# A change to a kernel

A Trainium2 kernel in raw Bass. Each change is traced through the code before it is run; then its result is given, and at the end why.

## The inputs

From the reference program:

~~~python
D_MODEL = 1024
BATCH = 1
SEQ = 256
DEPTH = 1
D_MIX = D_MODEL
HEAD_DIM = 64
MLSTM_HEADS = (D_MIX // 2) // HEAD_DIM
MOBA_HEADS = (D_MIX // 2) // HEAD_DIM
MLSTM_WIDTH = MLSTM_HEADS * HEAD_DIM
MOBA_WIDTH = MOBA_HEADS * HEAD_DIM
MLSTM_CHUNK = 128
CONV_WIDTH = 4
MOBA_BLOCK = 256
MOBA_TOPK = 3
MOBA_Q_CHUNK = 64
N_EXPERTS = 32
TOP_K = 4
D_FF = D_MODEL
SWIGLU_LIMIT = 7.0
SWIGLU_ALPHA = 1.702
PLE_DIM = 256
RMS_EPS = 1e-6
PROJ_COLS = 4 * MLSTM_WIDTH + 2 * MLSTM_HEADS + 3 * MOBA_WIDTH
kernel_name = "hymba_mlstm_moba_moe_block"
_drawn_inputs = setup_inputs
def setup_inputs(seed: int = 0) -> dict:
    key = jax.random.key(seed)
    ks = jax.random.split(key, 24)
    L = DEPTH
    def nrm(k, shape, scale):
        return jax.random.normal(k, shape, jnp.float32) * scale
    return {
        "x": nrm(ks[0], (BATCH, SEQ, D_MODEL), 1.0),
        "p": nrm(ks[1], (DEPTH, BATCH, SEQ, PLE_DIM), 1.0),
        "mix_norm_g": 1.0 + nrm(ks[2], (L, D_MODEL), 0.02),
        "w_in": nrm(ks[3], (L, D_MODEL, PROJ_COLS), D_MODEL ** -0.5),
        "conv_w": nrm(ks[4], (L, CONV_WIDTH, 2 * MLSTM_WIDTH), CONV_WIDTH ** -0.5),
        "conv_b": nrm(ks[5], (L, 2 * MLSTM_WIDTH), 0.02),
        "igate_b": nrm(ks[6], (L, MLSTM_HEADS), 0.1),
        "fgate_b": jnp.linspace(3.0, 6.0, MLSTM_HEADS, dtype=jnp.float32) + nrm(ks[7], (L, MLSTM_HEADS), 0.1),
        "mlstm_head_g": 1.0 + nrm(ks[8], (L, MLSTM_HEADS, HEAD_DIM), 0.02),
        "q_norm_g": 1.0 + nrm(ks[9], (L, HEAD_DIM), 0.02),
        "k_norm_g": 1.0 + nrm(ks[10], (L, HEAD_DIM), 0.02),
        "w_out": nrm(ks[11], (L, D_MIX, D_MODEL), D_MIX ** -0.5),
        "ffn_norm_g": 1.0 + nrm(ks[12], (L, D_MODEL), 0.02),
        "w_router": nrm(ks[13], (L, D_MODEL, N_EXPERTS), D_MODEL ** -0.5),
        "b_router": nrm(ks[14], (L, N_EXPERTS), 0.01),
        "w_gate_up": nrm(ks[15], (L, N_EXPERTS, D_MODEL, 2 * D_FF), D_MODEL ** -0.5),
        "b_gate_up": nrm(ks[16], (L, N_EXPERTS, 2 * D_FF), 0.02),
        "w_down": nrm(ks[17], (L, N_EXPERTS, D_FF, D_MODEL), D_FF ** -0.5),
        "b_down": nrm(ks[18], (L, N_EXPERTS, D_MODEL), 0.02),
        "ple_norm_g": 1.0 + nrm(ks[19], (L, D_MODEL), 0.02),
        "w_ple_gate": nrm(ks[20], (L, D_MODEL, D_MODEL), D_MODEL ** -0.5),
        "w_ple_proj": nrm(ks[21], (L, PLE_DIM, D_MODEL), PLE_DIM ** -0.5),
    }
def setup_inputs(seed=0):
    import zlib
    import numpy as np
    out = dict(_drawn_inputs(seed))
    spreads = {}
    factors = {'igate_b': 64.0,
     'q_norm_g': 4.822,
     'b_gate_up': 5.928,
     'b_down': 6.833,
     'ple_norm_g': 46.166}
    for name, (base, spread) in spreads.items():
        noise = np.random.default_rng([zlib.crc32(name.encode()), seed]).standard_normal(out[name].shape)
        drawn = base * np.exp(spread * noise) if base else spread * noise
        out[name] = __import__('jax').numpy.asarray(drawn.astype(out[name].dtype))
    for name, factor in factors.items():
        out[name] = (out[name] * factor).astype(out[name].dtype)
    return out
~~~

## The kernel

This version passes the check below. Parts that the changes do not touch are left out, as marked.

~~~python
from contextlib import ExitStack
import concourse.bass as bass
from concourse import mybir
F32 = mybir.dt.float32
I32 = mybir.dt.int32
U32 = mybir.dt.uint32
ALU = mybir.AluOpType
ACT = mybir.ActivationFunctionType
AX = mybir.AxisListType
P = 128
EPS = 1e-6
LIMIT = 7.0
# ... lines 13 to 17 left out
def hybrid_layer(nc, x, p, mix_norm_g, w_in, conv_w, conv_b, igate_b, fgate_b, mlstm_head_g, q_norm_g,
                 k_norm_g, w_out, ffn_norm_g, w_router, b_router, w_gate_up, b_gate_up, w_down, b_down,
                 ple_norm_g, w_ple_gate, w_ple_proj, out):
    S, D = x.shape[1:]
# ... lines 22 to 24 left out
    K = D // P
    TT = S // P
    W = H * DH
    CONV = conv_w.shape[1]
    PAIRS = E // 2
    NB = 512
    HALVES = D // NB
    IG = 4 * W
    MB = IG + 2 * H
    SECTIONS = [MB, MB + W, MB + 2 * W, 0, W, 2 * W, 3 * W]
# ... lines 35 to 51 left out
    TRI = P + S
    ROWS = 10
    QUADS = TT * HALVES
    ROUNDS = PAIRS + 1
    assert S == 2 * P and D == 2 * NB and W == NB and 2 * DH == P and PLE == 2 * P and E == 32
# ... lines 57 to 74 left out
    with ctx:
        def sb(name, shape, dt=F32):
            return ctx.enter_context(nc.sbuf_tensor(name, shape, dt))
        def sem(name):
            return ctx.enter_context(nc.semaphore(name))
        hu = ctx.enter_context(nc.psum_tensor("hu", [P, 4, NB], F32))
        po = ctx.enter_context(nc.psum_tensor("po", [P, 2, NB], F32))
        aux = ctx.enter_context(nc.psum_tensor("aux", [P, 2, NB], F32))
        ring = sb("ring", [P, RING, 4096])
        ident = sb("ident", [P, P])
        iota_e = sb("iota_e", [P, E])
# ... lines 86 to 91 stand in the diff
        sel_part = sb("sel_part", [P, E])
        eps_t = sb("eps_t", [P, 1])
        bias = sb("bias", [P, D])
        xt = sb("xt", [P, TT, D])
        big1 = sb("big1", [P, TT * D])
        pt_in = sb("pt_in", [P, TT, PLE])
        num_xg = sb("num_xg", [P, TT * H * (DH + 1) + K * P])
        early = sb("early", [P, 3 * 2 * TRI + 5 * S])
        stat = sb("stat", [P, 64])
        acol = sb("acol", [P, TT, H])
        emc = sb("emc", [P, TT, H])
        negmax = sb("negmax", [P, 2, 2])
        psum_ = sb("psum_", [P, 2, 2])
        lg = sb("lg", [P, TT, E])
        top = sb("top", [P, TT, 8])
        topi = sb("topi", [P, TT, 8], U32)
        topf = sb("topf", [P, TT, 8])
        mask = sb("mask", [P, TT, E])
        gates = sb("gates", [P, TT, E])
        posm = sb("posm", [P, TT, E + 2])
        cnt = sb("cnt", [P, 8])
        npass_i = sb("npass_i", [1, 1], I32)
# ... lines 114 to 122 left out
        tri, before, ones, dist, small = (const(n) for n in (P, P, P, TRI, 256))
        VX = TT * H * (DH + 1)
        hT = ring[:, 6, 0:K * S].rearrange("p (k s) -> p k s", k=K)
        big3 = ring[:, 6, K * S:2 * K * S]
        vx = ring[:, 7, 0:VX].rearrange("p (t h d) -> p t h d", t=TT, h=H)
        vb = ring[:, 7, VX:VX + TT * W].rearrange("p (t n) -> p t n", t=TT)
        og = ring[:, 7, VX + TT * W:VX + 2 * TT * W].rearrange("p (t n) -> p t n", t=TT)
        mixT = ring[:, 8, 0:K * S].rearrange("p (k s) -> p k s", k=K)
        big2 = ring[:, 8, K * S:2 * K * S]
        num = num_xg[:, 0:VX].rearrange("p (t h d) -> p t h d", t=TT, h=H)
        w_if = ring[:, 7, VX:VX + K * 32].rearrange("p (k c) -> p k c", k=K)
        gpart = num_xg[:, 0:S]
# ... lines 135 to 140 stand in the diff
        bqT = big3.rearrange("p (k s) -> p k s", k=K)
        normed = ring[:, 8, 0:K * S].rearrange("p (i n) -> p i n", n=NB)
        xs = big1[:].rearrange("p (t d) -> p t d", t=TT)
        h2 = xs
        hm = xs
        expo, dmat, smat = (early[:, i * 2 * TRI:(i + 1) * 2 * TRI].rearrange("p (a b) -> p a b", a=2) for i in range(3))
# ... lines 147 to 152 stand in the diff
        gatesT = early[64:64 + E, 5 * S:6 * S]
        junk = early[:, 1536:1536 + NB]
        lpart = early[:, 2048:2048 + S]
        eq = early[:, 2304:2304 + S].rearrange("p (t e k) -> p t e k", t=TT, e=E)
        glu = early[:, 1536:1536 + NB]
        lin = early[:, 2048:2048 + NB]
        sig = early[:, 2560:2560 + NB]
        actT = early[:, 3072:3072 + NB].rearrange("p (f s) -> p f s", s=P)
        out_s = num_xg[:, 0:2 * NB].rearrange("p (e n) -> p e n", e=2)
        pT = pt_in[:].rearrange("p t n -> p (t n)").rearrange("p (k s) -> p k s", s=S)
        lin2 = ring[:, X3_SLOT, 0:TT * D].rearrange("p (t d) -> p t d", t=TT)
        y_junk = early[:, 2560:2560 + NB]
        x3T = ring[:, X3_SLOT, TT * D:TT * D + K * S].rearrange("p (k s) -> p k s", k=K)
        const_ready = sem("const_ready")
        zero_ready = sem("zero_ready")
# ... lines 168 to 173 stand in the diff
        ring_full = [sem(f"ring_full{i}") for i in range(RING)]
        chunk_done = sem("chunk_done")
        job_ps = sem("job_ps")
        gpart_ps = sem("gpart_ps")
        gpart_ready = sem("gpart_ready")
        ss_ready = sem("ss_ready")
# ... lines 180 to 189 left out
        lpart_ready = sem("lpart_ready")
        logit_ps = sem("logit_ps")
        route = sem("route")
        mask_ready = sem("mask_ready")
        negtop_ready = sem("negtop_ready")
        gates_ready = sem("gates_ready")
# ... lines 196 to 202 stand in the diff
        gate_ps = sem("gate_ps")
        gate_step = sem("gate_step")
        gate_act = sem("gate_act")
        gcol_ps = sem("gcol_ps")
        acol_ready = sem("acol_ready")
        emc_ready = sem("emc_ready")
# ... lines 209 to 275 left out
        w_in_k = w_in[0].rearrange("(k p) n -> p k n", p=P)
# ... lines 277 to 284 left out
        def slot(n, width, parts):
            return ring[:, PRE_SLOT[n], 0:parts * width].rearrange("p (k n) -> p k n", n=width)
        def wait_chunk(eng, n):
            eng.wait_ge(ring_full[PRE_SLOT[n]], 16 * PRE_SLOT[:n + 1].count(PRE_SLOT[n]))
# ... lines 289 to 321 left out
        QUAD_BANKS = [hu[:, 2, :], hu[:, 3, :], po[:, 0, :], po[:, 1, :]]
        X3_BANKS = [po[:, 1, :], hu[:, 0, :], hu[:, 2, :], hu[:, 3, :]]
        LAST_BANKS = [aux[:, 0, :], aux[:, 1, :], hu[:, 1, :], po[:, 0, :]]
        def quad(buf, q):
            return buf[:, q // HALVES, (q % HALVES) * NB:(q % HALVES + 1) * NB]
        negm_d = nc.dram_tensor("negm_scratch", (H, S), F32).ap()
        block = ctx.enter_context(nc.Block())
        @block.sync
        def _(sp):
            for tt in range(TT):
                sp.dma_start(xt[:, tt, :], x_src[:, tt, :]).then_inc(x_loaded[tt], 16)
            def load(n, dst, src):
# ... lines 334 to 340 stand in the diff
                load(n, slot(n, NB, K), w_in_k[:, :, SECTIONS[n]:SECTIONS[n] + NB])
                if n == 5:
                    sp.dma_start(pt_in[:], p_src).then_inc(late_loaded, 16)
                    sp.dma_start(g_head[:], mlstm_head_g[0].rearrange("h d -> (h d)")
                                 .rearrange("(o n) -> o n", o=1).to_broadcast([P, W])).then_inc(late_loaded, 16)
                    sp.dma_start(g_perm[:], ffn_norm_g[0].rearrange("(q k) -> q k", k=K)).then_inc(late_loaded, 16)
                    sp.dma_start(brb[:], b_router.to_broadcast([P, E])).then_inc(late_loaded, 16)
            load(CHUNK_WO_B, slot(CHUNK_WO_B, D, 4), w_out_k[:, 4:8, :])
            sp.dma_start(w_r[:], w_router[0].rearrange("(k p) e -> p k e", p=P)).then_inc(wr_loaded, 16)
            for j in range(2):
                sp.dma_start(bias[32 * j:32 * j + E, :], b_gate_up[0][:, j * D:(j + 1) * D]).then_inc(late_loaded, 16)
            sp.dma_start(bias[64:64 + E, :], b_down[0]).then_inc(late_loaded, 16)
            sp.wait_ge(negm_stored, 16)
            sp.dma_start(negbc.rearrange("p h s -> p (h s)"), negm_d.rearrange("h s -> (h s)").rearrange("(o n) -> o n", o=1)
                         .to_broadcast([P, H * S])).then_inc(negbc_loaded, 16)
            load(CHUNK_WO_A, slot(CHUNK_WO_A, D, 4), w_out_k[:, 0:4, :])
            def load_position(m):
                dst = ring[:, SLOT_OF[m], :]
                full = ring_full[SLOT_OF[m]]
                if AT[m] is None:
                    sp.dma_start(w_pp, w_pp_k).then_inc(full, 16)
# ... lines 362 to 365 left out
                if m in HALVED:
                    sp.dma_start(dst[:, 0:2 * D], src[:, 0:2 * D]).then_inc(half_loaded, 16)
                else:
                    sp.dma_start(dst, src).then_inc(full, 16)
            def load_second_half(m):
# ... lines 371 to 373 left out
                sp.dma_start(ring[:, SLOT_OF[m], 2 * D:4 * D], src[:, 2 * D:4 * D]).then_inc(ring_full[SLOT_OF[m]], 16)
            def refill(ps, m):
                if m == RING:
                    sp.wait_ge(half_done, ps + 1)
                else:
                    wait_released(sp, ps, occupant(m))
                load_position(m)
                if m == RING:
                    wait_released(sp, ps, occupant(m))
# ... lines 383 to 385 left out
            for m in range(RING):
                if m == 6:
                    sp.wait_ge(hm_ready, 2)
                elif m == 8:
                    sp.wait_ge(lpart_ps, TT)
                elif m == 9:
                    sp.wait_ge(pos_ps, TT)
                else:
                    sp.wait_ge(chunk_done, FREED[m])
# ... lines 395 to 397 left out
            sp.wait_ge(npass_ready, 1)
            npass = sp.value_load(npass_i[0:1, 0:1], min_val=1, max_val=S // SLOTS)
            with sp.If(npass > 1):
                with sp.Fori(1, npass) as ps:
                    for m in range(RING):
                        wait_released(sp, ps - 1, max(i for i in range(POSITIONS) if SLOT_OF[i] == SLOT_OF[m]))
# ... lines 404 to 406 left out
            for c in range(2):
                wait_released(sp, npass - 1, occupant(POSITIONS + c))
                sp.dma_start(final_slot(c, D, 4), w_pg_k[:, 4 * c:4 * c + 4, :]).then_inc(ring_full[SLOT_OF[POSITIONS + c]], 16)
            for q in range(QUADS):
                sp.wait_ge(fin_step, 2 * q + 2)
                sp.dma_start(quad(out_dst, q), quad(xs, q)).then_inc(stored, 16)
            sp.wait_ge(stored, 16 * TT * HALVES)
        @block.gpsimd
        def _(pool):
            g = nc.gpsimd
            g.memset(eps_t[:], EPS).then_inc(const_ready, 1)
            g.memset(rows, 0.0).then_inc(zero_ready, 1)
            g.memset(w_if, 0.0).then_inc(zero_ready, 1)
            g.memset(ident[:], 0.0).then_inc(zero_ready, 1)
            g.memset(sel_part[:], 0.0).then_inc(zero_ready, 1)
            pool.wait_ge(zero_ready, 4)
            g.affine_select(out=ident[:], in_=ident[:], compare_op=ALU.not_equal, fill=1.0, base=0,
                            pattern=[[-1, P]], channel_multiplier=1).then_inc(const_ready, 1)
            pool.wait_ge(const_ready, 2)
            for j in range(4):
                d = sel_part[32 * j:32 * j + 32, :]
                g.affine_select(out=d, in_=d, compare_op=ALU.not_equal, fill=1.0, base=0,
                                pattern=[[-1, E]], channel_multiplier=1).then_inc(const_ready, 1)
            pool.wait_ge(const_ready, 6)
            g.memset(zrow[:], 0.0).then_inc(const_ready, 1)
# ... lines 432 to 438 left out
            g.affine_select(out=dist[:, 0:P], in_=dist[:, 0:P], compare_op=ALU.is_ge, fill=MASKED, base=0,
                            pattern=[[-1, P]], channel_multiplier=1).then_inc(const_ready, 1)
            g.affine_select(out=dist[:, P:TRI], in_=dist[:, P:TRI], compare_op=ALU.is_ge, fill=MASKED, base=P,
                            pattern=[[-1, S]], channel_multiplier=1).then_inc(const_ready, 1)
            g.affine_select(out=tri[:], in_=tri[:], compare_op=ALU.is_ge, fill=0.0, base=0,
                            pattern=[[1, P]], channel_multiplier=-1).then_inc(const_ready, 1)
            g.affine_select(out=before[:], in_=before[:], compare_op=ALU.is_gt, fill=0.0, base=0,
                            pattern=[[1, P]], channel_multiplier=-1).then_inc(const_ready, 1)
            g.memset(ones[:], 1.0).then_inc(const_ready, 1)
            g.memset(vx[:, :, :, DH:DH + 1], 1.0).then_inc(const_ready, 1)
            g.iota(iota_e[:], pattern=[[1, E]], base=0, channel_multiplier=0,
                   allow_small_or_imprecise_dtypes=True).then_inc(const_ready, 1)
            g.iota(iota_s[:], pattern=[[1, SLOTS]], base=1, channel_multiplier=0,
                   allow_small_or_imprecise_dtypes=True).then_inc(const_ready, 1)
            def mask_decay(h):
                pool.wait_ge(dmat_ready, h + 1)
                d = decays[:, h % 4, :].rearrange("p (b s) -> p b s", b=3)[:, 0:3:2, :]
                g.tensor_tensor(d, d, tri[:].rearrange("p (o s) -> p o s", o=1).to_broadcast([P, 2, P]),
                                ALU.mult).then_inc(dmask_ready, 1)
            def head_squares(grp):
                pool.wait_ge(post_step, POST * grp + 4)
                c = grp * S
                g.tensor_tensor(hm[:, :, W + c:W + c + S], hm[:, :, c:c + S], hm[:, :, c:c + S], ALU.mult)\
                 .then_inc(post_sq, 1)
            def output_gain(tt):
                pool.wait_ge(og_ready, tt + 1)
                g.tensor_tensor(og[:, tt, :], og[:, tt, :], g_head[:], ALU.mult).then_inc(ogg_ready, 1)
# ... lines 466 to 475 left out
            pool.wait_ge(cols_ready, 1)
            g.tensor_tensor(w_r[:], w_r[:], cols[:, :, 9:10].to_broadcast([P, K, E]), ALU.mult).then_inc(wr_ready, 1)
        @block.tensor
        def _(pe):
            mm = nc.tensor.matmul
            tr = nc.tensor.transpose
# ... lines 482 to 492 left out
            def job(j):
# ... lines 494 to 499 left out
                if j < J_QK or j >= J_V:
                    tt = j % 2
                    for k in range(K):
                        last = mm(bank, hT[:, k, tt * P:(tt + 1) * P], slot(n, NB, K)[:, k, :],
                                  start=(k == 0), stop=(k == K - 1))
                else:
                    ct = (j - J_QK) % 4
                    for k in range(K):
                        last = mm(bank[:, 0:S], slot(n, NB, K)[:, k, ct * P:(ct + 1) * P], hT[:, k, :],
                                  start=(k == 0), stop=(k == K - 1))
                done_job(j, last)
            def w_out_part(q, ks):
                tt, b = divmod(q, HALVES)
                for k in ks:
                    n = CHUNK_WO_B if k >= 4 else CHUNK_WO_A
                    last = mm(hu[:, q, :], mixT[:, k, tt * P:(tt + 1) * P], slot(n, D, 4)[:, k % 4, b * NB:(b + 1) * NB],
# ... lines 516 to 533 stand in the diff
            pe.wait_ge(hT_act, 8)
            pe.wait_ge(hT_dve, 2)
            for k in range(K):
                c = 32 * (k % 4)
# ... lines 538 to 550 stand in the diff
            def norm_transposes(i):
                pe.wait_ge(normed_ready, i + 1)
                if i >= 2:
# ... lines 554 to 559 stand in the diff
            for j in range(1, 5):
                job(j)
                norm_transposes(j - 1)
                if j == 1:
                    for c, src in enumerate((arow, negmt)):
                        for tt in range(TT):
                            last = tr(hu[:, 2 + c, tt * H:(tt + 1) * H], src[:, tt * P:(tt + 1) * P], ident[0:H, 0:H])
                    last.then_inc(gcol_ps, 1)
            job(5)
            def head_rows(h):
                return slice(DH * (h % 2), DH * (h % 2) + DH)
            def moba_scores(i):
                if i == 0:
# ... lines 573 to 575 left out
                for tt, (lo, hi) in enumerate(((0, P), (P, TRI))):
                    for h in (2 * i, 2 * i + 1):
                        r = head_rows(h)
                        q, k = bqT[r, h // 2, :], bqT[r, 4 + h // 2, :]
                        last = mm(po[:, h % 2, lo:hi], q[:, tt * P:(tt + 1) * P], k[:, 0:hi - lo], start=True, stop=True)
                last.then_inc(bscore_ps, 1)
            def moba_transposes(h):
# ... lines 583 to 588 left out
                for b in range(3):
                    last = tr((aux[:, 0, :] if h % 2 else hu[:, 2, :])[:, b * P:(b + 1) * P],
                              smat[:, h % 2, b * P:(b + 1) * P], ident[:])
                last.then_inc(pnT_ps, 1)
            def moba_values(i):
# ... lines 594 to 598 left out
                bank = aux[:, 1, :] if i % 2 else hu[:, 3, :]
                for tt, (lo, hi) in enumerate(((0, S), (S, TRI))):
                    for h in (2 * i, 2 * i + 1):
                        last = mm(bank[head_rows(h), tt * P:S], vb[:, tt, h * DH:(h + 1) * DH], dmat[:, h % 2, lo:hi],
# ... lines 603 to 614 left out
            def mlstm_scores(i):
                pe.wait_ge(qk_ready, K)
                if i == 0:
                    pe.wait_ge(const_ready, CONSTS)
# ... lines 619 to 627 left out
            def mlstm_num(h):
# ... lines 629 to 639 left out
                mm(bank[:, n:2 * n], s[:, S:TRI], vx[:, 1, h, :], start=False, stop=True).then_inc(num_ps, 1)
# ... lines 641 to 678 left out
            for k in range(PLE // P):
                for tt in range(TT):
                    last = tr(aux[:, 1, k * S + tt * P:k * S + tt * P + P], pt_in[:, tt, k * P:(k + 1) * P], ident[:])
# ... lines 682 to 686 left out
            def quad_transposes(q, bank):
                for j in range(4):
                    last = tr(bank[:, j * P:(j + 1) * P], quad(xt, q)[:, j * P:(j + 1) * P], ident[:])
                last.then_inc(xq_ps, 1)
            def logit_parts(tt):
                pe.wait_ge(xq_ready, HALVES * (tt + 1))
                for k in range(K):
                    c = 32 * (k % 4)
                    last = mm(aux[c:c + E, tt, 0:P], w_r[:, k, :], x2T[:, k, tt * P:(tt + 1) * P], start=(k < 4),
                              stop=(k >= 4), skip_group_check=True)
                last.then_inc(lpart_ps, 1)
            def logits(tt):
                pe.wait_ge(lpart_ready, tt + 1)
                mm(aux[:, tt, P:P + E], lpart[:, tt * P:(tt + 1) * P], sel_part[:], start=True, stop=True).then_inc(logit_ps, 1)
            def gather_part(tt, c, first):
                for k in range(4 * c, 4 * c + 4):
                    last = mm(hu[:, 2 + c, (k % 4) * P:(k % 4 + 1) * P], h2[:, tt, k * P:(k + 1) * P],
# ... lines 704 to 706 left out
            def counts(tt):
                pe.wait_ge(mask_ready, tt + 1)
                if tt == 0:
                    pe.wait_ge(hmT_ready, 2)
                    mm(po[:, 0, 0:E], before[:], mask[:, 0, :], start=True, stop=True).then_inc(pos_ps, 1)
                    for b in range(2):
                        mm(po[:, 1, b * E:(b + 1) * E], ones[:], mask[:, 0, :], start=(b == 0), stop=False, skip_group_check=True)
                else:
                    for b in range(2):
                        last = mm(po[:, 1, b * E:(b + 1) * E], (ones if b else before)[:], mask[:, 1, :], start=False, stop=True,
# ... lines 717 to 730 left out
            quad_transposes(2, hu[:, 2, :])
            w_out_part(3, range(2, 4)).then_inc(chunk_done, 1)
            counts(0)
            pe.wait_ge(y_done, 4)
            quad_transposes(3, hu[:, 3, :])
            pe.wait_ge(pT_ready, 1)
# ... lines 737 to 748 stand in the diff
                for k in range(4 * c, 4 * c + 4):
                    for tt in range(TT):
                        last = mm(bank[:, (k % 4) * P:(k % 4 + 1) * P], h2[:, tt, k * P:(k + 1) * P],
                                  onehot[:, tt, :, :].rearrange("p e s -> p (e s)"), start=(tt == 0), stop=(tt == TT - 1))
                last.then_inc(xg_ps, 1)
            def scatter_expert(q, e, bank):
                tt, n = divmod(q, HALVES)
                r = slice(n * SLOTS, (n + 1) * SLOTS)
                return mm(bank, ghotT[r, e, tt * P:(tt + 1) * P], out_s[r, e, :], start=(e == 0), stop=(e == 1))
            def scatter(tt):
                for e in range(2):
                    for n in range(HALVES):
                        last = scatter_expert(HALVES * tt + n, e, aux[:, n, :])
                last.then_inc(scatter_ps, 1)
            def ple(q):
                tt, n = divmod(q, HALVES)
                for k in range(PLE // P):
                    last = mm(aux[:, n, :], pT[:, k, tt * P:(tt + 1) * P], w_pp[:, k, n * NB:(n + 1) * NB],
                              start=(k == 0), stop=(k == PLE // P - 1))
                last.then_inc(ple_ps, 1)
            def expert_rows(part, expert):
                return sel_part[32 * part:32 * part + E, expert:expert + 1].to_broadcast([E, SLOTS])
            def up_bias(e, expert):
                for b in range(2):
                    for n in range(HALVES):
                        mm(hu[n * SLOTS:(n + 1) * SLOTS, 2 * e + b, :], expert_rows(b, expert),
                           bias[32 * b:32 * b + E, n * NB:(n + 1) * NB], start=False, stop=False, skip_group_check=True)
            def up_block(e, w, k):
                for b in range(2):
                    for n in range(HALVES):
                        o = k % 2 * 2 * D + b * D + n * NB
                        last = mm(hu[n * SLOTS:(n + 1) * SLOTS, 2 * e + b, :], xg[:, k, e * SLOTS:(e + 1) * SLOTS],
                                  w[:, o:o + NB], start=(k == 0), stop=(k == K - 1), skip_group_check=True)
                return last
            def act_transposes():
                for f in range(4):
                    last = tr(po[:, 1, f * P:(f + 1) * P], glu[:, f:NB:4], ident[:])
                last.then_inc(actT_ps, 1)
            def gate_rows():
                for tt in range(TT):
                    last = mm(aux[64:64 + E, 0, tt * P:(tt + 1) * P], gates[:, tt, :], ident[:], start=True, stop=True)
                last.then_inc(gatesT_ps, 1)
            def bias_y(tt):
                for n in range(HALVES):
                    last = mm(aux[:, n, :], gatesT[:, tt * P:(tt + 1) * P], bias[64:64 + E, n * NB:(n + 1) * NB],
                              start=True, stop=True)
                last.then_inc(scatter_ps, 1)
            def down_rows(h, w, bank, fs):
                for f in fs:
                    for n in range(HALVES):
                        o = f * D + n * NB
                        last = mm(bank[n * SLOTS:(n + 1) * SLOTS, :], actT[:, f, h * SLOTS:(h + 1) * SLOTS], w[:, o:o + NB],
# ... lines 801 to 804 left out
            with pe.Fori(0, npass) as ps:
                for pair in range(PAIRS):
# ... lines 807 to 864 left out
                    if pair < PAIRS - 1:
# ... lines 866 to 891 left out
                        for c in range(2):
                            gather_half(c, aux[:, c, :])
# ... lines 894 to 926 left out
            for q in range(QUADS):
                tt, n = divmod(q, HALVES)
                for k in range(K):
                    if q == 0 and k % 4 == 0:
                        wait_final_chunk(pe, npass, k // 4)
                    if n == 0 and k == 0:
                        pe.wait_ge(hT_act, 12 + 4 * tt)
                    if n == 0 and k == 4:
                        pe.wait_ge(hT_dve, 6 + 4 * tt)
                    last = mm(LAST_BANKS[q], x3T[:, k, tt * P:(tt + 1) * P],
                              final_slot(k // 4, D, 4)[:, k % 4, n * NB:(n + 1) * NB],
                              start=(k == 0), stop=(k == K - 1))
                last.then_inc(fin_ps, 1)
        @block.vector
        def _(dve):
            v = nc.vector
            def rstd(i):
                dve.wait_ge(root_ready, i + 1)
# ... lines 945 to 963 stand in the diff
                v.tensor_reduce(ss, xs[:, i % 2, 0:W].rearrange("p (h d) -> p h d", h=H), AX.X, ALU.add).then_inc(nstat, 1)
                dve.wait_ge(nroot, i + 1)
                v.reciprocal(small[:, 3 * H:4 * H], small[:, 2 * H:3 * H]).then_inc(nstat, 1)
                dve.wait_ge(nstat, 2 * i + 2)
                if i >= 2:
                    dve.wait_ge(normT_ps, i - 1)
                v.tensor_tensor(normed[:, i % 2, :].rearrange("p (h d) -> p h d", h=H),
                                hu[:, i % 2, :].rearrange("p (h d) -> p h d", h=H),
                                small[:, 3 * H:4 * H].rearrange("p (h o) -> p h o", o=1).to_broadcast([P, H, DH]),
                                ALU.mult).then_inc(normed_ready, 1)
            def normed_transposed(i):
                dve.wait_ge(normT_ps, i + 1)
                j, tt = 4 * (i // 2), i % 2
                v.tensor_scalar(bqT[:, j:j + 4, tt * P:(tt + 1) * P],
                                aux[:, i % 2, :].rearrange("p (j t) -> p j t", j=4),
                                cols[:, 0, 7 + i // 2:8 + i // 2], DH ** -0.5 if i < 2 else 1.0,
                                ALU.mult, ALU.mult).then_inc(bqT_ready, 1)
            normed_half(0)
            dve.wait_ge(gate_ps, 1)
            dve.wait_ge(const_ready, 7)
# ... lines 984 to 988 left out
            gate(v.tensor_scalar(fpre, aux[0:H, 0, S:2 * S], fg_bias[:, 0:1], None, ALU.add))
            gate(v.tensor_scalar(fneg, fpre, -1.0, None, ALU.mult))
# ... lines 991 to 995 left out
            gate(v.scalar_tensor_tensor(out=arow[:], in0=aux[0:H, 0, 0:S], scalar=ig_bias[:, 0:1], in1=blog,
                                        op0=ALU.add, op1=ALU.subtract))
            gate(v.tensor_tensor_scan(mrow[:], zrow[:], arow[:], 0.0, ALU.add, ALU.max))
            gate(v.tensor_scalar(negm[:], mrow[:], -1.0, None, ALU.mult))
            gate(v.scalar_tensor_tensor(out=negmt[:], in0=mrow[:], scalar=-1.0, in1=blog,
                                        op0=ALU.mult, op1=ALU.subtract))
# ... lines 1002 to 1009 left out
            def moba_max(h):
# ... lines 1011 to 1013 left out
                v.scalar_tensor_tensor(out=b, in0=dist[:], scalar=slope, in1=po[:, h % 2, 0:TRI],
                                       op0=ALU.mult, op1=ALU.add).then_inc(bias_ready, 1)
# ... lines 1016 to 1018 left out
            dve.wait_ge(const_ready, CONSTS)
            def normalised(h):
# ... lines 1021 to 1024 left out
                for tt, (lo, hi) in enumerate(((0, P), (P, TRI))):
                    v.tensor_scalar(smat[:, h % 2, lo:hi], smat[:, h % 2, lo:hi], inv[:, tt:tt + 1], None,
                                    ALU.mult).then_inc(pn_ready, 1)
            def convolved(h):
# ... lines 1029 to 1032 left out
                for back in range(1, CONV):
                    dve.wait_ge(conv_step, CONV * h + back)
                    v.scalar_tensor_tensor(out=qkT[:, h, back:S], in0=src[:, 0:S - back],
                                           scalar=cols[:, h, 5 - back:6 - back], in1=qkT[:, h, back:S],
                                           op0=ALU.mult, op1=ALU.add).then_inc(conv_step, 1)
# ... lines 1038 to 1047 left out
            def residual(q):
# ... lines 1049 to 1052 left out
                v.tensor_tensor(quad(xt, q), quad(xt, q), hu[:, q, :], ALU.add).then_inc(y_done, 1)
# ... lines 1054 to 1058 left out
            def mlstm_output(grp):
# ... lines 1060 to 1081 left out
                v.tensor_tensor(h3, h3, g3, ALU.mult).then_inc(hm_ready, 1)
# ... lines 1083 to 1088 left out
            def tile_rstd(tt):
                dve.wait_ge(ss_ready, TT + HALVES * (tt + 1))
                c = 24 + 2 * tt
                v.tensor_tensor(stat[:, 2 + tt:3 + tt], stat[:, c:c + 1], stat[:, c + 1:c + 2], ALU.add).then_inc(sum_ready, 1)
                rstd(TT + tt)
            def route_tile(tt):
# ... lines 1095 to 1106 left out
                v.tensor_scalar(stat[:, 32 + tt:33 + tt], top[:, tt, 0:1], -1.0, None, ALU.mult).then_inc(negtop_ready, 1)
# ... lines 1108 to 1124 left out
            def weighted_scores(h):
# ... lines 1126 to 1129 left out
                v.scalar_tensor_tensor(out=smat[:, h % 2, :], in0=po[:, h % 2, 0:TRI], scalar=DH ** -0.5,
                                       in1=decays[:, h % 4, :], op0=ALU.mult, op1=ALU.mult).then_inc(smat_ready, 1)
# ... lines 1132 to 1165 left out
            def gathered(count, banks):
                for c in range(2):
                    dve.wait_ge(xg_ps, count + (c + 1))
                    v.tensor_tensor(xg[:, 4 * c:4 * c + 4, :], banks[:, c, :].rearrange("p (k s) -> p k s", k=4),
                                    g_perm[:, 4 * c:4 * c + 4].rearrange("p (k o) -> p k o", o=1).to_broadcast([P, 4, P]),
                                    ALU.mult).then_inc(xg_ready, 1)
# ... lines 1172 to 1180 left out
            def add_y(tt, banks):
                for n in range(HALVES):
                    q = tt * HALVES + n
                    v.tensor_tensor(quad(xt, q), quad(xt, q), banks[q], ALU.add).then_inc(y_done, 1)
            dve.wait_ge(npass_ready, 1)
            npass = dve.value_load(npass_i[0:1, 0:1], min_val=1, max_val=S // SLOTS)
            with dve.Fori(0, npass) as ps:
                for pair in range(PAIRS):
                    pairs = ps * PAIRS
                    experts = ps * (2 * PAIRS)
                    def activation(e):
                        n = 2 * pair + e
                        wait_part(dve, ps, pair, 0, e, 3)
                        if e:
                            dve.wait_ge(actT_ps, experts + n)
                        v.tensor_scalar(glu, hu[:, 2 * e, :], LIMIT, None, ALU.min).then_inc(glu_ready, 1)
                        v.tensor_scalar(lin, hu[:, 2 * e + 1, :], LIMIT, -LIMIT, ALU.min, ALU.max).then_inc(lin_ready, 1)
                        dve.wait_ge(sig_ready, experts + (n + 1))
                        v.tensor_tensor(glu, glu, sig, ALU.mult).then_inc(gated_ready, 1)
                        dve.wait_ge(lin_ready, experts + (n + 1))
                        dve.wait_ge(gated_ready, experts + (n + 1))
                        v.scalar_tensor_tensor(out=glu, in0=lin, scalar=1.0, in1=glu,
                                               op0=ALU.add, op1=ALU.mult).then_inc(act_ready, 1)
# ... lines 1204 to 1208 left out
                    for tt in range(TT):
                        last = v.tensor_tensor(ghot[:, tt, :, :, :],
                                               onehot[:, tt, :, :].rearrange("p e (r s) -> p e r s", r=1).to_broadcast([P, 2, 2, SLOTS]),
                                               gates[:, tt, 2 * pair:2 * pair + 2].rearrange("p (e r s) -> p e r s", r=1, s=1)
                                               .to_broadcast([P, 2, 2, SLOTS]), ALU.mult)
# ... lines 1214 to 1219 left out
                    for tt in range(TT):
                        dve.wait_ge(scatter_ps, ps * (TT * ROUNDS) + (pair * TT + tt + 1))
                        add_y(tt, [aux[:, 0, :], aux[:, 1, :]] * TT)
# ... lines 1223 to 1229 left out
                    gathered(ps * (2 * PAIRS) + (2 * pair + 2), hu[:, 2:4, :] if pair == PAIRS - 1 else aux)
# ... lines 1231 to 1237 left out
            def quad_columns(q):
                dve.wait_ge(xq_ps, QUADS + q + 1)
                for j in range(4):
                    k = 4 * (q % HALVES) + j
                    v.tensor_scalar(x3T[:, k, q // HALVES * P:(q // HALVES + 1) * P], X3_BANKS[q][:, j * P:(j + 1) * P],
                                    cols[:, k, 1:2], None, ALU.mult).then_inc(hT_dve, 1)
            for tt in range(TT):
                quad_columns(2 * tt + 1)
            for tt in range(TT):
                dve.wait_ge(ss_ready, 3 * TT + HALVES * (tt + 1))
                c = 28 + 2 * tt
                v.tensor_tensor(stat[:, 4 + tt:5 + tt], stat[:, c:c + 1], stat[:, c + 1:c + 2], ALU.add).then_inc(sum_ready, 1)
                rstd(2 * TT + tt)
            for q in range(QUADS):
# ... lines 1252 to 1254 left out
                v.tensor_tensor(quad(xs, q), quad(lin2, q), quad(ple_s, q), ALU.mult).then_inc(fin_step, 1)
                dve.wait_ge(fin_step, 2 * q + 1)
                v.tensor_tensor(quad(xs, q), quad(xs, q), quad(xt, q), ALU.add).then_inc(fin_step, 1)
        @block.scalar
        def _(act):
            a = nc.scalar
            def root(i, src, wait):
# ... lines 1262 to 1273 stand in the diff
            for r, g in ((7, q_norm_g), (8, k_norm_g)):
                for c in range(2):
                    act.dma_start(rows[r:r + 1, c * DH:(c + 1) * DH], g).then_inc(rows_loaded, 16)
            act.dma_start(rows[9:10, :], ffn_norm_g).then_inc(rows_loaded, 16)
            for tt in range(TT):
                act.wait_ge(x_loaded[tt], 16)
# ... lines 1280 to 1291 stand in the diff
                if i >= 2:
                    act.wait_ge(nstat, 2 * (i - 2) + 1)
                a.activation(xs[:, i % 2, 0:W], hu[:, i % 2, :], ACT.Square).then_inc(sq_ready, 1)
                act.wait_ge(nstat, 2 * i + 1)
                a.activation(small[:, 2 * H:3 * H], small[:, 0:H], ACT.Sqrt, scale=1.0 / DH, bias=eps_t[:]).then_inc(nroot, 1)
                if i == 0:
# ... lines 1298 to 1314 left out
            def moba_pair(i):
                act.wait_ge(bo_ps, i + 1)
                a.copy(mixT[:, 4 + i, :], (aux[:, 1, :] if i % 2 else hu[:, 3, :])[:, 0:S]).then_inc(bo_ready, 1)
            def probabilities_transposed(h):
# ... lines 1319 to 1321 left out
                a.copy(dmat[:, h % 2, :], (aux[:, 0, :] if h % 2 else hu[:, 2, :])[:, 0:TRI]).then_inc(pnT_ready, 1)
# ... lines 1323 to 1334 left out
            act.wait_ge(const_ready, CONSTS)
# ... lines 1336 to 1341 left out
            def numerator(h):
                act.wait_ge(num_ps, h + 1)
                a.copy(num[:, :, h, :], aux[:, h % 2, 0:2 * (DH + 1)].rearrange("p (t d) -> p t d", t=TT)).then_inc(num_ready, 1)
# ... lines 1345 to 1347 left out
            def head_roots(grp):
                act.wait_ge(post_step, POST * grp + 5)
                a.activation(small[:, 88:96], small[:, 80:88], ACT.Sqrt, scale=1.0 / DH, bias=eps_t[:]).then_inc(post_act, 1)
# ... lines 1351 to 1377 left out
            a.copy(pT.rearrange("p k s -> p (k s)"), aux[:, 1, :]).then_inc(pT_ready, 1)
            def quad_squares(q, col, buf):
                act.wait_ge(ss_ready, TT + col - 24)
                a.activation(buf, quad(xt, q), ACT.Square, accum_out=stat[:, col:col + 1]).then_inc(ss_ready, 1)
            def quad_columns_x2(q):
                act.wait_ge(xq_ps, q + 1)
                tt, n = divmod(q, HALVES)
                a.copy(x2T[:, 4 * n:4 * n + 4, tt * P:(tt + 1) * P], hu[:, q, :].rearrange("p (j t) -> p j t", j=4))\
                 .then_inc(xq_ready, 1)
            def logit_rows(tt):
                act.wait_ge(lpart_ps, tt + 1)
                a.copy(lpart[:, tt * P:(tt + 1) * P], aux[:, tt, 0:P]).then_inc(lpart_ready, 1)
# ... lines 1390 to 1396 stand in the diff
            x2_squares(0)
            quad_columns_x2(0)
            x2_squares(1)
            root(TT, stat[:, 2:3], True)
            quad_columns_x2(1)
            logit_rows(0)
# ... lines 1403 to 1407 left out
            root(TT + 1, stat[:, 3:4], True)
            logit_rows(1)
            tile_h2(1)
            for tt in range(TT):
                act.wait_ge(negtop_ready, tt + 1)
                a.activation(gates[:, tt, :], lg[:, tt, :], ACT.Exp, bias=stat[:, 32 + tt:33 + tt]).then_inc(route_exp, 1)
            act.wait_ge(npass_ready, 1)
            npass = act.value_load(npass_i[0:1, 0:1], min_val=1, max_val=S // SLOTS)
            with act.Fori(0, npass) as ps:
                for pair in range(PAIRS):
                    pairs = ps * PAIRS
                    experts = ps * (2 * PAIRS)
                    def sigmoid(e):
                        act.wait_ge(glu_ready, experts + (2 * pair + e + 1))
                        a.activation(sig, glu, ACT.Sigmoid, scale=ALPHA).then_inc(sig_ready, 1)
# ... lines 1423 to 1428 left out
                    def ple_quad(q):
                        act.wait_ge(ple_ps, ps * QUADS + (q + 1))
                        a.copy(quad(ple_s, q), aux[:, q % HALVES, :]).then_inc(ple_ready, 1)
# ... lines 1432 to 1435 left out
                    if pair == 0:
                        act.wait_ge(gatesT_ps, ps + 1)
                        a.copy(gatesT, aux[64:64 + E, 0, 0:S]).then_inc(gatesT_ready, 1)
# ... lines 1439 to 1454 left out
            def quad_columns_x3(tt):
                q = 2 * tt
                act.wait_ge(xq_ps, QUADS + q + 1)
                for j in range(4):
                    a.activation(x3T[:, j, tt * P:(tt + 1) * P], X3_BANKS[q][:, j * P:(j + 1) * P], ACT.Copy,
                                 scale=cols[:, j, 1:2]).then_inc(hT_act, 1)
# ... lines 1461 to 1471 left out
            for q in range(QUADS):
# ... lines 1473 to 1475 left out
                a.activation(quad(lin2, q), LAST_BANKS[q], ACT.Sigmoid,
                             scale=stat[:, 16 + 2 * TT + tt:17 + 2 * TT + tt]).then_inc(fin_sig, 1)
# ... lines 1478 to 1494 left out
~~~

## The check

Each version is built for the chip and then run in the instruction-level simulator with its race detector on. The run must end, and the outputs must be finite and agree with the reference within bounds. A version can fail by a data race, a semaphore race, a deadlock, NaN or inf, wrong values, a read of memory that it has not written, or a refusal by the build. The simulator fills memory that was never written with NaN and refuses most reads of bytes that still belong to an earlier tile.

## Change 1, to the kernel above

~~~diff
--- before.py
+++ after.py
@@ -86,6 +86,7 @@
         iota_s = sb("iota_s", [P, SLOTS])
         cols = sb("cols", [P, K, ROWS])
         g_perm = sb("g_perm", [P, K])
+        g_mix = sb("g_mix", [P, K])
         brb = sb("brb", [P, E])
         ig_bias = sb("ig_bias", [H, 1])
         fg_bias = sb("fg_bias", [H, 1])
@@ -135,6 +136,7 @@
         w_pp = ring[:, SLOT_OF[PLE_AT], 0:PLE // P * D].rearrange("p (k n) -> p k n", n=D)
         ple_s = ring[:, SLOT_OF[PLE_AT], PLE // P * D:PLE // P * D + TT * D].rearrange("p (t d) -> p t d", t=TT)
         rows = big3[0:ROWS, 0:D]
+        mix_row = big3[32:33, 0:D]
         fpre, fneg, fln, blog = (big3[0:H, D + i * S:D + (i + 1) * S] for i in range(4))
         qkT = big2.rearrange("p (k s) -> p k s", k=K)
         x2T = qkT
@@ -147,6 +149,7 @@
         decays = early[:, 0:2 * 2 * TRI].rearrange("p (a b) -> p a b", a=4)
         arow, mrow, negm, negmt, zrow = (early[0:H, 6 * TRI + i * S:6 * TRI + (i + 1) * S] for i in range(5))
         xg = num_xg[:, VX:VX + K * P].rearrange("p (k s) -> p k s", k=K)
+        diag = early[:, 0:TT * P].rearrange("p (t q) -> p t q", t=TT)
         onehot = early[:, 0:S].rearrange("p (t e s) -> p t e s", t=TT, e=2)
         ghot = early[:, S:3 * S].rearrange("p (t e r s) -> p t e r s", t=TT, e=2, r=2)
         ghotT = early[:, 3 * S:5 * S].rearrange("p (e t) -> p e t", e=2)
@@ -168,6 +171,10 @@
         x_loaded = [sem(f"x_loaded{t}") for t in range(TT)]
         wr_loaded = sem("wr_loaded")
         rows_loaded = sem("rows_loaded")
+        mix_loaded = sem("mix_loaded")
+        first_loaded = sem("first_loaded")
+        mix_ps = sem("mix_ps")
+        mix_ready = sem("mix_ready")
         small_loaded = sem("small_loaded")
         late_loaded = sem("late_loaded")
         wo_ps = sem("wo_ps")
@@ -196,7 +203,8 @@
         pos_ps = sem("pos_ps")
         cols_ps = sem("cols_ps")
         cols_ready = sem("cols_ready")
-        xs_ready = sem("xs_ready")
+        diag_ready = sem("diag_ready")
+        h2_ready = sem("h2_ready")
         xT_ps = sem("xT_ps")
         hT_act = sem("hT_act")
         hT_dve = sem("hT_dve")
@@ -334,7 +342,8 @@
                 if n >= 6:
                     sp.wait_ge(chunk_done, n - 6 + 1)
                 sp.dma_start(dst, src).then_inc(ring_full[PRE_SLOT[n]], 16)
-            load(0, slot(0, NB, K), w_in_k[:, :, SECTIONS[0]:SECTIONS[0] + NB])
+            sp.dma_start(slot(0, NB, K)[:, 0:4, :], w_in_k[:, 0:4, SECTIONS[0]:SECTIONS[0] + NB]).then_inc(first_loaded, 16)
+            load(0, slot(0, NB, K)[:, 4:K, :], w_in_k[:, 4:K, SECTIONS[0]:SECTIONS[0] + NB])
             sp.wait_ge(zero_ready, 2)
             sp.dma_start(w_if[:, :, 0:2 * H], w_in_k[:, :, IG:IG + 2 * H]).then_inc(small_loaded, 16)
             for n in range(1, len(SECTIONS)):
@@ -516,18 +525,20 @@
                               start=(k == 4), stop=(k == 3))
                 return last
             pe.wait_ge(const_ready, 2)
-            pe.wait_ge(rows_loaded, 16 * 9)
+            pe.wait_ge(mix_loaded, 16)
             for k in range(K):
-                last = tr(aux[:, 0, k * ROWS:(k + 1) * ROWS], rows[:, k * P:(k + 1) * P], ident[0:ROWS, 0:ROWS])
-            last.then_inc(cols_ps, 1)
+                last = tr(aux[:, 0, k:k + 1], mix_row[:, k * P:(k + 1) * P], ident[32:33, 32:33])
+            last.then_inc(mix_ps, 1)
             for tt in range(TT):
-                pe.wait_ge(xs_ready, tt + 1)
+                pe.wait_ge(x_loaded[tt], 16)
+                pe.wait_ge(diag_ready, tt + 1)
                 for k in range(K):
-                    last = tr(QUAD_BANKS[2 * tt + k // 4][:, (k % 4) * P:(k % 4 + 1) * P], xs[:, tt, k * P:(k + 1) * P], ident[:])
+                    last = mm(QUAD_BANKS[2 * tt + k // 4][:, (k % 4) * P:(k % 4 + 1) * P], xt[:, tt, k * P:(k + 1) * P],
+                              diag[:, tt, :], start=True, stop=True)
                     if k % 4 == 3:
                         last.then_inc(xT_ps, 1)
-            wait_chunk(pe, 0)
-            pe.wait_ge(hT_act, 4)
+            pe.wait_ge(first_loaded, 16)
+            pe.wait_ge(hT_dve, 1)
             for k in range(4):
                 mm(hu[:, 0, :], hT[:, k, 0:P], slot(0, NB, K)[:, k, :], start=(k == 0), stop=False, skip_group_check=True)
             pe.wait_ge(small_loaded, 16 * 3)
@@ -538,13 +549,18 @@
                 last = mm(aux[c:c + 32, 1, 0:S], w_if[:, k, :], hT[:, k, :], start=(k < 4), stop=(k >= 4),
                           skip_group_check=True)
             last.then_inc(gpart_ps, 1)
+            pe.wait_ge(rows_loaded, 16 * 8)
+            for k in range(K):
+                last = tr(aux[:, 1, S + k * ROWS:S + (k + 1) * ROWS], rows[:, k * P:(k + 1) * P], ident[0:ROWS, 0:ROWS])
+            last.then_inc(cols_ps, 1)
+            wait_chunk(pe, 0)
             for k in range(4, K):
                 last = mm(hu[:, 0, :], hT[:, k, 0:P], slot(0, NB, K)[:, k, :], start=False, stop=(k == K - 1),
                           skip_group_check=True)
             done_job(0, last)
             pe.wait_ge(gpart_ready, 1)
             pe.wait_ge(const_ready, 6)
-            pe.wait_ge(cols_ready, 1)
+            pe.wait_ge(mix_ready, 1)
             for gi in range(2):
                 last = mm(aux[0:H, 0, gi * S:(gi + 1) * S], sel_part[:, gi * H:(gi + 1) * H], gpart, start=True, stop=True)
             last.then_inc(gate_ps, 1)
@@ -554,6 +570,8 @@
                     pe.wait_ge(bqT_ready, i - 1)
                 elif i == 0:
                     pe.wait_ge(gate_step, GATE_STEPS)
+                else:
+                    pe.wait_ge(cols_ready, 1)
                 for j in range(4):
                     last = tr(aux[:, i % 2, j * P:(j + 1) * P], normed[:, i % 2, j * P:(j + 1) * P], ident[:])
                 last.then_inc(normT_ps, 1)
@@ -737,12 +755,12 @@
             logit_parts(1)
             logits(1)
             pe.wait_ge(onehot_ready, 1)
-            pe.wait_ge(xs_ready, TT + 1)
+            pe.wait_ge(h2_ready, 1)
             for c in range(2):
                 gather_part(0, c, True)
             counts(1)
             pe.wait_ge(onehot_ready, 2)
-            pe.wait_ge(xs_ready, 2 * TT)
+            pe.wait_ge(h2_ready, TT)
             for c in range(2):
                 gather_part(1, c, False).then_inc(xg_ps, 1)
             def gather_half(c, bank):
@@ -945,19 +963,23 @@
                 v.reciprocal(stat[:, 16 + i:17 + i], stat[:, 8 + i:9 + i]).then_inc(rstd_ready, 1)
                 dve.wait_ge(rstd_ready, i + 1)
                 return stat[:, 16 + i:17 + i]
+            dve.wait_ge(const_ready, 2)
             for tt in range(TT):
                 r = rstd(tt)
-                v.tensor_scalar(xs[:, tt, :], xt[:, tt, :], r, None, ALU.mult).then_inc(xs_ready, 1)
+                v.tensor_scalar(diag[:, tt, :], ident[:], r, None, ALU.mult).then_inc(diag_ready, 1)
                 if tt == 0:
-                    dve.wait_ge(cols_ps, 1)
-                    v.tensor_copy(cols[:].rearrange("p k r -> p (k r)"), aux[:, 0, 0:K * ROWS]).then_inc(cols_ready, 1)
-            dve.wait_ge(cols_ready, 1)
+                    dve.wait_ge(mix_ps, 1)
+                    v.tensor_copy(g_mix[:], aux[:, 0, 0:K]).then_inc(mix_ready, 1)
+            dve.wait_ge(mix_ready, 1)
             for tt in range(TT):
-                dve.wait_ge(xT_ps, 2 * tt + 2)
-                v.tensor_tensor(hT[:, 4:K, tt * P:(tt + 1) * P], QUAD_BANKS[2 * tt + 1].rearrange("p (k t) -> p k t", k=4),
-                                cols[:, 4:K, 0:1].to_broadcast([P, 4, P]), ALU.mult).then_inc(hT_dve, 1)
+                dve.wait_ge(xT_ps, 2 * tt + 1)
+                v.tensor_tensor(hT[:, 0:4, tt * P:(tt + 1) * P], QUAD_BANKS[2 * tt].rearrange("p (k t) -> p k t", k=4),
+                                g_mix[:, 0:4].rearrange("p (k o) -> p k o", o=1).to_broadcast([P, 4, P]), ALU.mult).then_inc(hT_dve, 1)
             dve.wait_ge(gpart_ps, 1)
             v.tensor_copy(gpart, aux[:, 1, 0:S]).then_inc(gpart_ready, 1)
+            dve.wait_ge(cols_ps, 1)
+            v.tensor_copy(cols[:].rearrange("p k r -> p (k r)"), aux[:, 1, S:S + K * ROWS]).then_inc(cols_ready, 1)
+            dve.wait_ge(cols_ready, 1)
             def normed_half(i):
                 ss = small[:, 0:H]
                 dve.wait_ge(sq_ready, i + 1)
@@ -1262,12 +1284,12 @@
                 if wait:
                     act.wait_ge(sum_ready, i - 1)
                 a.activation(stat[:, 8 + i:9 + i], src, ACT.Sqrt, scale=1.0 / D, bias=eps_t[:]).then_inc(root_ready, 1)
+            act.dma_start(mix_row, mix_norm_g).then_inc(mix_loaded, 16)
             act.dma_start(ig_bias[:], igate_b.rearrange("o h -> h o")).then_inc(small_loaded, 16)
             act.dma_start(fg_bias[:], fgate_b.rearrange("o h -> h o")).then_inc(small_loaded, 16)
             act.wait_ge(const_ready, 1)
             a.activation(emc[:, 0, 0:1], eps_t[:], ACT.Sqrt).then_inc(root_warm, 1)
             act.wait_ge(zero_ready, 1)
-            act.dma_start(rows[0:1, :], mix_norm_g).then_inc(rows_loaded, 16)
             act.dma_start(rows[1:2, :], ple_norm_g).then_inc(rows_loaded, 16)
             act.dma_start(rows[2:2 + CONV, :], conv_w[0]).then_inc(rows_loaded, 16)
             act.dma_start(rows[6:7, :], conv_b).then_inc(rows_loaded, 16)
@@ -1280,12 +1302,12 @@
                 a.activation(xs[:, tt, :], xt[:, tt, :], ACT.Square, accum_out=stat[:, tt:tt + 1]).then_inc(ss_ready, 1)
                 act.wait_ge(ss_ready, tt + 1)
                 root(tt, stat[:, tt:tt + 1], False)
-            act.wait_ge(cols_ready, 1)
+            act.wait_ge(mix_ready, 1)
             for tt in range(TT):
-                act.wait_ge(xT_ps, 2 * tt + 1)
-                for k in range(4):
-                    a.activation(hT[:, k, tt * P:(tt + 1) * P], QUAD_BANKS[2 * tt][:, k * P:(k + 1) * P], ACT.Copy,
-                                 scale=cols[:, k, 0:1]).then_inc(hT_act, 1)
+                act.wait_ge(xT_ps, 2 * tt + 2)
+                for k in range(4, K):
+                    a.activation(hT[:, k, tt * P:(tt + 1) * P], QUAD_BANKS[2 * tt + 1][:, (k - 4) * P:(k - 3) * P], ACT.Copy,
+                                 scale=g_mix[:, k:k + 1]).then_inc(hT_act, 1)
             act.wait_ge(root_warm, 1)
             for i in range(4):
                 wait_job(act, J_NORM + i)
@@ -1390,7 +1412,7 @@
             def tile_h2(tt):
                 act.wait_ge(rstd_ready, TT + tt + 1)
                 a.activation(h2[:, tt, :].rearrange("p (k q) -> p k q", k=K), xt[:, tt, :].rearrange("p (q k) -> p k q", k=K),
-                             ACT.Copy, scale=stat[:, 16 + TT + tt:17 + TT + tt]).then_inc(xs_ready, 1)
+                             ACT.Copy, scale=stat[:, 16 + TT + tt:17 + TT + tt]).then_inc(h2_ready, 1)
             def x2_squares(q):
                 act.wait_ge(y_done, q + 1)
                 quad_squares(q, 24 + q, junk)
~~~

### Trace

1. The hunks, in order.
- New SBUF tile `g_mix` [128, 8].
- `mix_row` is `big3[32:33, 0:1024]`: ring slot 6, partition 32.
- `diag` is `early[:, 0:256]`, shape [128, 2, 128].
- New semaphores `mix_loaded`, `first_loaded`, `mix_ps`, `mix_ready`.
- `xs_ready` is replaced by `diag_ready` and `h2_ready`.
- SP: chunk 0 is loaded in two DMAs, k 0..3 on `first_loaded` and k 4..7 on `ring_full`.
- PE: 8 transposes of `mix_row` into `aux[:, 0, 0:8]`. The x transposes become matmuls of `xt` by `diag` into `QUAD_BANKS`. The first half of job 0 waits on `first_loaded` and `hT_dve`.
- PE: the `rows` transposes move behind the `gpart` matmuls, into `aux[:, 1, 256:336]`. `wait_chunk(pe, 0)` moves down. The gate matmuls wait on `mix_ready`.
- PE: `norm_transposes(1)` waits on `cols_ready`.
- PE: the gathers wait on `h2_ready` 1 and 2.
- DVE: writes `diag` and `g_mix`, fills `hT` k 0..3, and copies `cols` later, from `aux[:, 1]`.
- ACT: the DMA of `mix_norm_g` goes to `mix_row`; the DMA to `rows[0:1]` is removed.
- ACT: fills `hT` k 4..7, scaled by `g_mix`.
- ACT: `tile_h2` increments `h2_ready`.

2. Space. `g_mix` adds 32 bytes per partition and five semaphores are added net. `RING` is left out, so no total can be formed.

3. `mix_row`. Does the early DMA meet the Pool memset? `g.memset(rows, 0.0)` covers partitions 0..9, and `mix_row` is partition 32. `hT` is columns 0..2047 of slot 6, while `big3` starts at 2048. The regions are disjoint. `pe.wait_ge(mix_loaded, 16)` meets the single DMA. Both transpose operands start at partition 32, one of the row positions 0/32/64/96 named in the Trainium skill, "TensorE: Matmul & The Clock Gate", and `ident[32:33, 32:33]` is 1.0 after `const_ready` 2. The output is fp32 in PSUM, one column per k.

4. Bank `aux[:, 0]`. PE writes columns 0..7 and `last.then_inc(mix_ps, 1)`. DVE does `dve.wait_ge(mix_ps, 1)` and then copies to `g_mix`, incrementing `mix_ready`. The next PE write there is the gate matmul, behind `pe.wait_ge(mix_ready, 1)`. Both readers of `g_mix` wait for `mix_ready` 1 as well. The bank passes PE to DVE to PE with a wait at each hand-over.

5. `diag`. `dve.wait_ge(const_ready, 2)` counts the `eps_t` memset and the `ident` select; Pool itself waits for 2 before any further increment, so the value is unambiguous. `rstd(tt)` ends with `dve.wait_ge(rstd_ready, i + 1)`. PE waits `diag_ready` 1 for tt 0 and 2 for tt 1, plus `x_loaded[tt]`. The product is out[d, q] = sum over t of xt[t, d] · r[t] · δ(t, q) = xt[q, d] · r[q], the transposed normed tile. Each `start=True` clears only written-bits of the bank, and nothing accumulates, so the four blocks survive. `arow` through `zrow` begin at column 6·384 = 2304, clear of 0..255. The first writers of `expo` and `decays` are left out.

6. The `hT` split. `xT_ps` reaches 1 after k = 3 of tt 0 (bank `hu[:, 2]`), 2 after k = 7 (`hu[:, 3]`), 3 for `po[:, 0]`, 4 for `po[:, 1]`. DVE waits 1 and 3 and reads `hu[:, 2]` and `po[:, 0]`. ACT waits 2 and 4 and reads `hu[:, 3]` and `po[:, 1]`; at k = 4 columns 0..127, at k = 7 columns 384..511. No two engines share a bank here. `hT_dve` 1 means k 0..3 of tt 0, exactly what the first four matmuls into `hu[:, 0]` read. Totals stay `hT_act` 8 and `hT_dve` 2, matching the two waits before the `gpart` matmuls and keeping the later offsets 12 and 6.

7. Chunk 0 and `rows_loaded`. `load(0, ...)` still increments `ring_full` once, so `wait_chunk` counts hold; k 0..3 is covered by `first_loaded` 16 and k 4..7 by the moved `wait_chunk(pe, 0)`. The `rows` DMAs now number 1 + 1 + 1 + 4 + 1 = 8, equal to `16 * 8`. Row 0 holds the memset zeros; the DMAs follow `act.wait_ge(zero_ready, 1)` as before.

8. Bank `aux[:, 1]`. `aux` is [128, 2, 512] fp32, so `aux[:, 1, :]` is 2 KiB per partition, one bank. The `gpart` matmuls write columns 0..255 at c = 0, 32, 64, 96, and `last.then_inc(gpart_ps, 1)`. DVE then runs `dve.wait_ge(gpart_ps, 1)` and `v.tensor_copy(gpart, aux[:, 1, 0:S])`, a read over all 128 partitions. PE's next lines are `pe.wait_ge(rows_loaded, 16 * 8)` and the eight transposes: k = 0 writes columns 256..265, k = 4 writes 296..305, k = 7 writes 326..335, each on all 128 partitions. Does anything separate the DVE read from these writes? `rows_loaded` is raised only by ACT's DMAs and says nothing of DVE. `pe.wait_ge(gpart_ready, 1)` stands after the transposes and after `done_job(0, last)`. `dve.wait_ge(cols_ps, 1)` stands after the `gpart` copy. Both hunks print these lines in full, with no gap between them. So the increment of `gpart_ps` releases the DVE read while PE goes straight on to write the same bank. The Trainium skill, "PSUM — Partial Sum Buffer", states that two engines on one bank and quadrant collide even at disjoint columns. The read and the writes are unordered on every schedule: a bank conflict.

9. The `cols` copy. It reads `aux[:, 1, 256:336]` after `cols_ps` 1. The next printed PE write to that bank is `norm_transposes(1)`, as 1 % 2 = 1, now behind `pe.wait_ge(cols_ready, 1)`. DVE waits on `cols_ready` itself and Pool still does. ACT lost its `cols_ready` wait; its printed read `cols[:, j, 1:2]` sits behind `xq_ps`, which PE raises after that wait. Any earlier ACT read of `cols` would lie in lines left out.

10. `xs` and `h2_ready`. DVE no longer writes `xs` at the start; ACT's first Squares are each followed by `act.wait_ge(ss_ready, tt + 1)` before the later Squares overwrite `xs`. `tile_h2` alone increments `h2_ready`, giving 1 and 2 where the old waits were 3 and 4 less DVE's two. The arithmetic agrees.

11. Deadlock. PE needs `mix_loaded`, then `diag_ready` 1, which needs only ACT's root. DVE needs `mix_ps`, raised before PE waits on `diag_ready`. ACT's two roots come before its `mix_ready` wait. `cols_ps` needs only DMAs that ACT issues earlier. The waits form no cycle.

12. Weighing. Values, counts and operands close in steps 3 to 7 and 9 to 11. The one fault found is step 8: the `rows` transposes into `aux[:, 1, 256:336]` against DVE's read of `aux[:, 1, 0:256]`, with no semaphore between them. It comes early, ahead of the places that rest on omitted lines. The forecast is a data race, reported as a PSUM bank conflict on `aux[:, 1]`.

Verdict before the run: it fails with a data race (chance of passing: 10 in 100).

### Result

The version failed with a data race.

~~~text
PsumBankConflict: PSUM bank conflict (core 0): PE WRITE(aux) and the earlier DVE READ(aux) both use PSUM bank 7, partitions 0-31, and nothing orders them: the earlier instruction is DVE instruction #8 and engine PE is only synchronized with DVE instructions through #7.
Prior Instruction I-4991 : DVE TensorCopy wait:S[gpart_ps]>=1 out=[dt.float32@num_xg_set:[[2064, 128], [1, 256]]] in=[dt.float32@aux_set+512:[[1024, 128], [1, 256]]]  update:S[gpart_ready]++1
Current Instruction I-1416 :  PE Matmult wait:S[rows_loaded]>=128 out=[dt.float32@aux_set+768:[[1024, 128], [1, 10]]] in=[dt.float32@ident_set:[[128, 10], [1, 10]], dt.float32@ring_set+26624:[[40960, 10], [1, 128]]] start_tensor_calc=True stop_tensor_calc=True is_transpose=True tile_size=(32, 128) tile_position=(0, 0) 
~~~

## Trying a fix

Step 8 found this fault. Bank 7 is `aux[:, 1, :]`: DVE's TensorCopy at `aux_set+512` fills `gpart`, and PE's transpose at `aux_set+768` waits only for `rows_loaded` 128. PE must await `gpart_ready` before those transposes, so its existing wait moves above them.

~~~diff
--- before.py
+++ after.py
@@ -550,4 +550,5 @@
                           skip_group_check=True)
             last.then_inc(gpart_ps, 1)
+            pe.wait_ge(gpart_ready, 1)
             pe.wait_ge(rows_loaded, 16 * 8)
             for k in range(K):
@@ -559,5 +560,4 @@
                           skip_group_check=True)
             done_job(0, last)
-            pe.wait_ge(gpart_ready, 1)
             pe.wait_ge(const_ready, 6)
             pe.wait_ge(mix_ready, 1)
~~~

The single increment of `gpart_ready` comes on the DVE copy itself, so all eight transposes now follow the read. That copy needs only `gpart_ps`, already raised by PE, so no cycle arises; the gate matmuls still come after the moved wait. Counts and space stay the same. The remaining risk is a fault that the bank conflict hid, chiefly the early columns shared by `diag` or an unprinted ACT read of `cols`. Chance of passing: 87 in 100.

The patched version passed the check.

The run confirms that the moved wait cures the conflict in the simulator; the patched version was not run on a chip. It gives up the overlap of the eight `rows` transposes, and of job 0's last four matmuls behind them, with DVE's `gpart` copy. Of these, only the transposes needed that order. Placing them after `done_job(0, last)` and the original wait would spare those matmuls; no run tested that.

## Why change 1 failed

The deciding rule is in the Trainium skill, "PSUM — Partial Sum Buffer", and the message agrees: two engines must be ordered per bank and quadrant, even at disjoint columns. In the original kernel the transposes went first, into `aux[:, 0]`, before any DVE read of it.

On a chip, an overlap in time raises `PSUM_COLLISION` and can give the reader wrong data, per that page (not run).

The trace in hindsight. The forecast was right, and step 8 decided it. Two sentences of step 11 are false as written. `cols_ps` does not need only ACT's DMAs, since PE reaches the `rows` transposes only after its waits on `first_loaded`, `small_loaded`, `hT_act` 8 and `hT_dve` 2. Nor does `diag_ready` 1 need only ACT's root, since DVE first waits for `const_ready` 2, which Pool raises. The step's conclusion, no cycle, stands. Step 2 formed no space total; the build settles that the kernel fits. Step 3's transpose from partition 32 was accepted by the build and came before the failure. Step 5 (first writers of `expo` and `decays`) and step 9 (ACT's lost `cols_ready` wait) rested on left-out lines. The patch touches neither `diag` nor any wait on `cols_ready`, so the patched version's run settles both points, for the simulator only.

To carry over. When a PE write is moved into spare columns of a PSUM bank, find every other engine's access to that bank and the same quadrants around the new position, and check that semaphore waits, direct or through another engine, put each one wholly before or wholly after the write; disjoint columns in one bank and quadrant give no protection.
